# A change to a kernel

A Trainium2 kernel in raw Bass. Each change is traced through the code before it is run; then its result is given, and at the end why.

## The inputs

From the reference program:

~~~python
D_MODEL = 1024
BATCH = 1
SEQ = 256
DEPTH = 2
GRID_W = 64
CTX_LEN = 256
DIFF_HEADS = D_MODEL // 256
DIFF_QK_DIM = 64
DIFF_V_DIM = 2 * DIFF_QK_DIM
DIFF_WIDTH = DIFF_HEADS * DIFF_V_DIM
GLA_HEADS = D_MODEL // 256
GLA_DK = 64
GLA_DV = 128
GLA_WIDTH = GLA_HEADS * GLA_DV
GLA_GATE_RANK = 16
GLA_GATE_NORMALIZER = 16.0
GLA_CHUNK = 64
MIX_WIDTH = DIFF_WIDTH + GLA_WIDTH
Q_BLOCK = 128
ROPE_THETA = 10000.0
D_FF = 2816
N_EXPERTS = 8
TOP_K = 2
N_DENSE = (DEPTH + 1) // 2
N_MOE = DEPTH // 2
N_MOD = 6
EPS = 1e-6
IN_SIZES = (2 * DIFF_HEADS * DIFF_QK_DIM, 2 * DIFF_HEADS * DIFF_QK_DIM, DIFF_WIDTH, GLA_HEADS * GLA_DK, GLA_HEADS * GLA_DK, GLA_WIDTH, GLA_WIDTH, 2 * GLA_GATE_RANK)
IN_OFFSETS = tuple(int(o) for o in np.cumsum(IN_SIZES)[:-1])
N_IN = int(sum(IN_SIZES))
kernel_name = 'hybrid_diffattn_gla_moe_dit_block'
_drawn_inputs = setup_inputs
def setup_inputs(seed: int = 0) -> dict:
    key = jax.random.key(seed)
    ks = jax.random.split(key, 24)
    f32 = jnp.float32
    nrm = lambda k, shape, s: jax.random.normal(k, shape, f32) * s
    gain = lambda k, shape: 1.0 + 0.02 * jax.random.normal(k, shape, f32)
    return {
        'x': nrm(ks[0], (BATCH, SEQ, D_MODEL), 1.0),
        'c': nrm(ks[1], (BATCH, D_MODEL), 1.0),
        'ctx': nrm(ks[2], (BATCH, CTX_LEN, D_MODEL), 1.0),
        'c_ctx': nrm(ks[3], (D_MODEL,), 1.0),
        'w_mod': nrm(ks[4], (DEPTH, D_MODEL, N_MOD * D_MODEL), 0.5 * D_MODEL ** -0.5),
        'b_mod': nrm(ks[5], (DEPTH, N_MOD * D_MODEL), 0.02),
        'g_pre_mix': gain(ks[6], (DEPTH, D_MODEL)),
        'g_post_mix': gain(ks[7], (DEPTH, D_MODEL)),
        'g_pre_ffn': gain(ks[8], (DEPTH, D_MODEL)),
        'g_post_ffn': gain(ks[9], (DEPTH, D_MODEL)),
        'w_in': nrm(ks[10], (DEPTH, D_MODEL, N_IN), D_MODEL ** -0.5),
        'gla_gate_w2': nrm(ks[11], (DEPTH, 2, GLA_GATE_RANK, GLA_HEADS * GLA_DK), GLA_GATE_RANK ** -0.5),
        'gla_gate_b': nrm(ks[12], (DEPTH, 2, GLA_HEADS * GLA_DK), 0.1),
        'diff_lambda': nrm(ks[13], (DEPTH, 4, DIFF_QK_DIM), 0.1),
        'diff_subln': gain(ks[14], (DEPTH, DIFF_V_DIM)),
        'gla_onorm': gain(ks[15], (DEPTH, GLA_DV)),
        'w_out': nrm(ks[16], (DEPTH, MIX_WIDTH, D_MODEL), MIX_WIDTH ** -0.5),
        'ffn_w1': nrm(ks[17], (N_DENSE, D_MODEL, D_FF), D_MODEL ** -0.5),
        'ffn_w3': nrm(ks[18], (N_DENSE, D_MODEL, D_FF), D_MODEL ** -0.5),
        'ffn_w2': nrm(ks[19], (N_DENSE, D_FF, D_MODEL), D_FF ** -0.5),
        'router': nrm(ks[20], (N_MOE, D_MODEL, N_EXPERTS), D_MODEL ** -0.5),
        'moe_w1': nrm(ks[21], (N_MOE, N_EXPERTS, D_MODEL, D_FF), D_MODEL ** -0.5),
        'moe_w3': nrm(ks[22], (N_MOE, N_EXPERTS, D_MODEL, D_FF), D_MODEL ** -0.5),
        'moe_w2': nrm(ks[23], (N_MOE, N_EXPERTS, D_FF, D_MODEL), D_FF ** -0.5),
    }
def setup_inputs(seed=0):
    import zlib
    import numpy as np
    out = dict(_drawn_inputs(seed))
    spreads = {}
    factors = {'g_pre_mix': 3.208,
     'g_post_mix': 4.336,
     'g_post_ffn': 5.976,
     'diff_lambda': 2.978,
     'diff_subln': 4.358,
     'gla_onorm': 3.93}
    for name, (base, spread) in spreads.items():
        noise = np.random.default_rng([zlib.crc32(name.encode()), seed]).standard_normal(out[name].shape)
        drawn = base * np.exp(spread * noise) if base else spread * noise
        out[name] = __import__('jax').numpy.asarray(drawn.astype(out[name].dtype))
    for name, factor in factors.items():
        out[name] = (out[name] * factor).astype(out[name].dtype)
    return out
~~~

## The kernel

This version passes the check below. Parts that the changes do not touch are left out, as marked.

~~~python
import itertools
from contextlib import ExitStack
import concourse.bass as bass
from concourse import mybir
F32 = mybir.dt.float32
F32R = mybir.dt.float32r
I32 = mybir.dt.int32
ACT = mybir.ActivationFunctionType
ALU = mybir.AluOpType
X_AXIS = mybir.AxisListType.X
P = 128
D_MODEL, CTX, LAT, DEPTH = 1024, 256, 256, 2
T = CTX + LAT
TILES = T // P
KT = D_MODEL // P
HEADS, QK, VD = 4, 64, 128
# ... lines 17 to 19 left out
D_FF = 2816
FT = D_FF // P
EXPERTS = 8
N_MOD = 6
GRID_W = 64
# ... lines 25 to 34 left out
FC = D_FF // 256
# ... lines 36 to 57 left out
C_IDENT, C_TRI, C_UPPER, C_ONES, C_PERM, C_IOTA = 0, 128, 384, 512, 640, 768
C_SELC, C_EPS, C_DESC, C_SUM, N_CONST = 1024, 1026, 1027, 1040, 1048
# ... lines 60 to 62 left out
N_COLS = V_LAYER + DEPTH * V_STRIDE + 4
# ... lines 64 to 88 left out
EXTRA = (2 * LAT - 1) // (P + 1)
PASSES_OF = EXPERTS + EXTRA
RUNS = (range(0, EXPERTS),) + tuple(range(p, p + 1) for p in range(EXPERTS, PASSES_OF))
RAW_RING, W_RING = 5, 4
# ... lines 93 to 99 left out
        for up, _, down in run_steps(passes):
# ... lines 101 to 104 left out
UNIT_LIST = pass_units()
UNIT_AT = {key: m for m, key in enumerate(UNIT_LIST)}
RUN_END = tuple((passes[-1] + 1) * EXPERT_UNITS for passes in RUNS)
def run_last(r):
    return (RUNS[r][-1] + 1) * FC - 1
def unit_of_expert(key):
# ... lines 111 to 116 stand in the diff
    return [(h, t) for t in token_tiles(l, "out") for h in range(HEADS)]
PAIR_ORDER = (0, 2, 1, 3)
def gla_items(l):
# ... lines 120 to 176 left out
BANKS = 8
# ... lines 178 to 180 left out
A_ACTT = 22528
A_GATE = 30720
A_V, A_GV, A_GG, A_GQ, A_GK = 34816, 36864, 38912, 40960, 41984
A_GL, A_GT, A_OD, A_GLRT = 43008, 45056, 47104, 49152
A_CONST = 49664
A_COLS = A_CONST + N_CONST
# ... lines 187 to 189 left out
A_AM = A_GW2
A_STAT = A_AM + 512
A_ROUTE = A_OD + 1024
A_AT, A_ATS, A_SIL = A_V, 46080, 48128
def release_points():
    at = {}
# ... lines 196 to 206 left out
        at[up_unit(j)] = ("job", FILL["GU", 0, j, 1])
    for i in range(DOWN_UNITS):
        at[U["down", 0] + i] = ("tile", 2 * i + 2) if i < DOWN_UNITS - LAST_UNITS else ("job", FILL["D", 0, TILES - 1, 1])
    return at
RELEASE = release_points()
PASSES = ((0, 0), (0, 1), (1, 0))
HALVES = (slice(0, UNIT // 2), slice(UNIT // 2, UNIT))
# ... lines 214 to 219 stand in the diff
        for s in shape[1:]:
            size *= s
        return nc.alloc_sbuf_tensor_at(name, shape, dt, offset=BASE + 4 * offset)
    stat_at = [A_STAT]
# ... lines 224 to 230 left out
    X = at("X", A_X, [P, TILES, D_MODEL])
# ... lines 232 to 265 left out
    const = at("const", A_CONST, [P, N_CONST])
    cols = at("cols", A_COLS, [P, N_COLS])
# ... lines 268 to 279 left out
    xt_hi = at("xt_hi", A_ACTT, [P, 2, KT, P], F32R)
    xt_lo = at("xt_lo", A_ACTT + 2048, [P, 2, KT, P], F32R)
    h2_hi = at("h2_hi", A_ACTT + 4096, [P, 2, D_MODEL], F32R)
    h2_lo = at("h2_lo", A_ACTT + 6144, [P, 2, D_MODEL], F32R)
    h2T_half = [at(f"h2T_half{i}", A_GATE + 2048 * i, [P, KT // 2, LAT]) for i in range(2)]
    y_moe = at("y_moe", A_GQ, [P, 2, D_MODEL])
    e_sil = at("e_sil", A_GL, [P, 2, 256])
    e_act = at("e_act", A_GL + 512, [P, 2, 256])
    sel = at("sel", A_GL + 1024, [P, 2, P], F32R)
    selT = at("selT", A_GL + 1280, [P, 2, 2, P], F32R)
    eT_hi = at("eT_hi", A_GL + 1792, [P, 2, 256], F32R)
    eT_lo = at("eT_lo", A_GL + 2304, [P, 2, 256], F32R)
    route = at("route", A_GL + 2816, [P, 2, 6, PASSES_OF])
    picked = at("picked", A_GL + 2952, [P, 2, 3, EXPERTS])
    rank, one = at("rank", A_GL + 3000, [P, EXPERTS]), at("one", A_GL + 3008, [P, EXPERTS])
    task = at("task", A_GL + 3016, [P, EXTRA])
# ... lines 296 to 301 stand in the diff
    w_hi_more, w_lo_more = at("w_hi_more", A_X, [P, UNIT], F32R), at("w_lo_more", A_GG, [P, UNIT], F32R)
    ssq, std, rstd = stat("ssq", 4), stat("std", 4), stat("rstd", 4)
    y_part = at("y_part", stat_at[0], [P, TILES, OUT_UNITS])
    stat_at[0] += 16
    y_ssq, y_std, y_rstd = stat("y_ssq", 4), stat("y_std", 4), stat("y_rstd", 4)
# ... lines 307 to 314 stand in the diff
    sub_gain = stat("sub_gain", DEPTH)
    row_max, neg_max, row_sum = (at(n, stat_at[0] + 8 * i, [P, 2, 2]) for i, n in
                                 enumerate(("row_max", "neg_max", "row_sum")))
    row_inv = at("row_inv", stat_at[0] + 24, [P, 4, 2])
# ... lines 319 to 323 left out
    psum = nc.alloc_psum_tensor("psum", [P, BANKS, 512], F32)
    ident, ones = const[:, C_IDENT:C_IDENT + P], const[:, C_ONES:C_ONES + P]
# ... lines 326 to 328 left out
    def sem(name):
        if name not in sems:
            sems[name] = nc.alloc_semaphore(name)
        return sems[name]
    loaded, cols_loaded, const_loaded, rope_loaded, gw2_loaded, stored = (
        sem(n) for n in ("loaded", "cols_loaded", "const_loaded", "rope_loaded", "gw2_loaded", "stored"))
# ... lines 335 to 364 left out
    def esem(name):
        return sem(f"e_{name}")
    more_arrived = [sem(f"more_arrived{i}") for i in range(RAW_RING)]
# ... lines 368 to 371 left out
    def raw_place(m):
        return raw_places[m % RAW_RING]
    def w_place(m):
        return hi_places[m % W_RING], lo_places[m % W_RING]
    def wait_used(eng, key):
# ... lines 377 to 382 stand in the diff
        eng.wait_ge(sem("tasks"), 1)
        return eng.value_load(task_i[0:1, k:k + 1], min_val=0, max_val=EXPERTS) > 0
    assert BASE + 4 * stat_at[0] <= nc.sbuf_usable_end, stat_at[0]
    weights, acts = (w_hi, w_lo), (act_hi, act_lo)
    y_mix_of, y_ffn_of, y_moe_of = (lambda t: y_mix[:, t, :]), (lambda t: y_ffn[:, t, :]), (lambda t: y_moe[:, t - 2, :])
    block = ctx.enter_context(nc.Block())
    @block.sync
    def _(sp):
        def load(slot, n):
            sp.dma_start(raw[:, slot, :], units[bass.ds(n, 1)].rearrange("a p n -> (a p) n")).then_inc(arrived[slot], 16)
        for n in range(RING):
            load(n, n)
        def wait_raw_free(n):
            if n in SPLIT_AT:
                sp.wait_ge(lo_ready, SPLIT_AT[n] + 1)
            else:
                sp.wait_ge(filled, RELEASE[n][1])
# ... lines 400 to 403 left out
        def load_more(m, at_expert):
            p, place = unit_of_expert(UNIT_LIST[m])
            sp.dma_start(raw_place(m), units[bass.ds(at_expert(p) * EXPERT_UNITS + (first - EXPERT_UNITS + place), 1)].rearrange(
                "a p n -> (a p) n")).then_inc(more_arrived[m % RAW_RING], 16)
        def wait_split(m):
            sp.wait_ge(esem("w_ready"), m - RAW_RING + 1)
        for m in range(RING):
            wait_raw_free(first + m - RING)
            load_more(m, lambda p: EXPERTS - p)
        sp.wait_ge(filled, FILL["MT", 1, KT - 1])
# ... lines 414 to 422 stand in the diff
            for m in range(RUN_END[k], RUN_END[k] + RAW_RING):
                wait_split(m)
                load_more(m, lambda p: expert)
            with sp.If(run_valid(sp, k)):
# ... lines 427 to 431 left out
            with sp.Else():
                for m in range(RUN_END[k], RUN_END[k] + RAW_RING):
                    sp.wait_ge(more_arrived[m % RAW_RING], 16 * (m // RAW_RING + 1))
        extra_loads(0)
        for n, t in enumerate(token_tiles(1, "out")):
            sp.wait_ge(x_added("ffn", 1, t), 1)
            sp.dma_start(out[0, n * P:(n + 1) * P, :], X[:, t, :]).then_inc(stored, 16)
        sp.wait_ge(stored, 32)
    @block.gpsimd
    def _(pool):
# ... lines 442 to 450 left out
        def select(p):
            chunk = 0 if p < EXPERTS else P
            done = esem("sel") if p < EXPERTS else esem("sel_more")
# ... lines 454 to 464 stand in the diff
                    select(extra)
    @block.scalar
    def _(act):
        split = [0]
        def split_upto(n):
            while split[0] <= min(n, U["moe", 1] - 1):
# ... lines 471 to 476 left out
                for part in HALVES:
                    act.activation(w_hi[:, i % RING, part], raw[:, i % RING, part], ACT.Copy).then_inc(hi_ready, 1)
        def copy_out(key, dst, src, scale=1.0):
            wait_filled(act, key)
            act.activation(dst, src, ACT.Copy, scale=scale).then_inc(emptied[JOBS[key] % BANKS], 1)
        act.dma_start(cols[:, :], cols_in).then_inc(cols_loaded, 16)
        act.dma_start(const[:, :], const_in).then_inc(const_loaded, 16)
        for i, src in enumerate((ctx_in, x_in)):
            act.dma_start(X[:, 2 * i:2 * i + 2, :],
                          src.rearrange("(t p) d -> p t d", p=P)).then_inc(x_loaded[i], 16)
        act.dma_start(wsm[:, :], wsm_in).then_inc(loaded, 16)
        act.dma_start(lam_in_sb[:, :, :, :, :].rearrange("p a b c d -> p (a b c d)"),
                      lam_in.to_broadcast([P, DEPTH * 4 * QK])).then_inc(loaded, 16)
# ... lines 490 to 493 left out
        def mod_step(kind, l, j, ahead=2):
# ... lines 495 to 507 left out
        def mean_square(name, l, stage, tiles, src, junk, wait, some=None):
# ... lines 509 to 751 left out
        for q in range(4):
            key = ("H2", q)
            wait_filled(act, key)
            act.activation(h2_hi[:, q // 2, (q % 2) * 512:(q % 2 + 1) * 512], bank(key), ACT.Copy).then_inc(sem("h2_hi"), 1)
        act.wait_ge(sem("top_gap"), 1)
        act.activation(rt[:, 4:6], rt[:, 4:6], ACT.Exp).then_inc(sem("top_exp"), 1)
        def high(m):
            if m >= len(UNIT_LIST):
                return
            if m >= W_RING:
                wait_used(act, UNIT_LIST[m - W_RING])
            act.wait_ge(more_arrived[m % RAW_RING], 16 * (m // RAW_RING + 1))
# ... lines 764 to 778 stand in the diff
            for h in range(2):
                if h == 0:
                    act.wait_ge(esem("out_half"), p + 1)
                else:
                    wait_used(act, ("down", p * FC + FC - 1))
# ... lines 784 to 815 stand in the diff
                wait_released(act, U["moe", 1] + m - RING)
            else:
                act.wait_ge(sem("xn_mix1"), TILES)
# ... lines 819 to 823 left out
        def finish(p):
            act.activation(std[:, 0:1], eps, ACT.Sqrt).then_inc(sem("root_table"), 1)
            for n in range(4):
                tt, h = divmod(n, 2)
                act.wait_ge(esem("added"), 4 * p + n + 1)
                if n >= 2:
                    act.wait_ge(sem("final_square"), n - 1)
                act.activation(y_junk[:, h * 512:(h + 1) * 512], y_moe[:, tt, h * 512:(h + 1) * 512], ACT.Square,
                               accum_out=y_part[:, 2 + tt, h:h + 1]).then_inc(sem("final_square"), 1)
# ... lines 833 to 848 left out
    def _(dve):
        steps = [0]
        def link(ins):
            steps[0] += 1
            ins.then_inc(sem("dve_step"), 1)
            dve.wait_ge(sem("dve_step"), steps[0])
# ... lines 855 to 881 left out
        def mod_step(kind, l, j, ahead=2):
# ... lines 883 to 977 left out
                        ins = dve.tensor_reduce(row_max[:, b, j:j + 1], bank(("S", l, i, j))[:, 0:keys], X_AXIS, ALU.max)
# ... lines 979 to 1185 left out
        def tokens_low(q):
            key = ("H2", q)
            part = slice((q % 2) * 512, (q % 2 + 1) * 512)
            dve.wait_ge(sem("h2_hi"), q + 1)
# ... lines 1190 to 1205 left out
        dve.sem_inc(sem("routed"), 1)
        tokens_low(2)
        tokens_low(3)
        def low(m):
            if m >= len(UNIT_LIST):
                return
            dve.wait_ge(esem("w_high"), m + 1)
            hi, lo = w_place(m)
# ... lines 1214 to 1223 stand in the diff
                part = slice(h * 512, (h + 1) * 512)
                dve.tensor_tensor(ey_lo[:, part], psum[:, down_bank(p, h), :], ey_hi[:, part].bitcast(F32),
                                  ALU.subtract).then_inc(esem("ey_lo"), 1)
        def added(p, n, bank_of):
            tt, part = n // 2, slice((n % 2) * 512, (n % 2 + 1) * 512)
# ... lines 1229 to 1231 left out
            if p:
                dve.wait_ge(esem("added"), 4 * (p - 1) + n + 1)
            dve.scalar_tensor_tensor(y_moe[:, tt, part], psum[:, bank_of, :], route[:, tt, 5, p:p + 1], y_moe[:, tt, part],
                                     ALU.mult, ALU.add).then_inc(esem("added"), 1)
        def product(g):
# ... lines 1237 to 1243 stand in the diff
            dve.tensor_tensor(eT_lo[:, g % 2, :], psum[:, TURN_BANK, (g % 2) * 256:(g % 2 + 1) * 256],
                              eT_hi[:, g % 2, :].bitcast(F32), ALU.subtract).then_inc(esem("eT_lo"), 1)
        def run(r):
            for up, turned, down in run_steps(RUNS[r]):
                ahead = lambda key: UNIT_AT[key] + W_RING
                p, c = divmod(up, FC) if up is not None else (None, None)
                if up is not None:
                    low(ahead(("up", up, 0)))
                    if c == 2 and 0 < p < EXPERTS:
# ... lines 1253 to 1284 stand in the diff
        low(2)
        low(3)
        run(0)
        def gated_half(n):
            tt, part = n // 2, slice((n % 2) * 512, (n % 2 + 1) * 512)
            dve.wait_ge(sem("final_square"), n + 1)
            dve.tensor_tensor(y_moe[:, tt, part], y_moe[:, tt, part], gate[:, 1, 1, part], ALU.mult).then_inc(
                sem("final_gate"), 1)
        def finish(p):
# ... lines 1294 to 1296 left out
            dve.wait_ge(esem("added"), 4 * p + 4 - 1)
# ... lines 1298 to 1329 left out
    def _(pe):
        def three(dst, lhs, rhs, first, last):
            for n, (a, b) in enumerate(PASSES):
                ins = pe.matmul(dst, lhs(a), rhs(b), start=first and n == 0, stop=last and n == 2)
            return ins
# ... lines 1335 to 1337 left out
        def mod_step(kind, l, j):
            key = (kind, l, j)
            if kind == "mod":
# ... lines 1341 to 1343 left out
                for k in range(KT):
                    group = slice(32 * (k % 4), 32 * (k % 4 + 1))
# ... lines 1346 to 1357 left out
        def gates_on_all(l, w, some):
            pe.wait_ge(sem(f"gate_cols{l}"), 4 * (w + 1))
            for s in some:
                for h in range(2):
                    key = ("GB", l, w, s, h)
                    wait_emptied(pe, key)
                    for k in range(4):
                        column = modc[:, l, 3 * w + 2, 4 * h + k, s:s + 1].to_broadcast([P, P])
# ... lines 1366 to 1448 left out
        def rotate(l):
            for b in range(4):
                key = ("rope", l, b)
                src = qT if b < 2 else kT
# ... lines 1453 to 1496 left out
        def gla(l):
# ... lines 1498 to 1521 left out
            for i in range(len(items) + 1):
# ... lines 1523 to 1535 left out
                if i >= 1:
# ... lines 1537 to 1550 left out
                    parts = [(half, d) for half in range(2) for d in range(2)
# ... lines 1552 to 1558 left out
        def out_projection(l):
            tiles = token_tiles(l, "out")
            pe.wait_ge(sem(f"merged{l}"), 2)
            for f in range(KT):
                key = ("MT", l, f)
                src = od if f < 4 else og
# ... lines 1565 to 1584 left out
        def dense_ffn():
# ... lines 1586 to 1611 left out
            def product(f, t, h):
                s, c0 = (U["down", 0] + f // 2) % RING, (f % 2) * D_MODEL + h * 512
                return three(bank(("D", 0, t, h)), lambda a: ffn_place(a, f)[:, t * P:(t + 1) * P],
                             lambda b: weights[b][:, s, c0:c0 + 512], f == 0, f == FT - 1)
# ... lines 1616 to 1651 left out
        for k in range(KT):
            for tt in range(2):
                wait_copied(pe, ("TT", 1, "ffn", tt, k // 4))
            group = slice(32 * (k % 4), 32 * (k % 4 + 1))
# ... lines 1656 to 1658 left out
        def tokens_back(q):
            key, tt = ("H2", q), q // 2
            wait_emptied(pe, key)
            for k in range(4):
                kk = 4 * (q % 2) + k
                wait_copied(pe, ("TT", 1, "ffn", tt, q % 2))
# ... lines 1665 to 1670 left out
        for tt in range(2):
# ... lines 1672 to 1681 left out
        for field_at, parts in ((0, ((upper, 0),)), (1, ((ones, 0), (upper, 1))), (2, ((ones, 0), (ones, 1)))):
            for n, (lhs, tt) in enumerate(parts):
                ins = pe.matmul(bank(key)[:, field_at * EXPERTS:(field_at + 1) * EXPERTS], lhs, route[:, tt, 3, 0:EXPERTS],
                                start=n == 0, stop=n == len(parts) - 1)
        ins.then_inc(filled, 1)
        wait_copied(pe, ("POS",))
# ... lines 1688 to 1711 stand in the diff
            pe.wait_ge(esem("selT_copy"), min(p + 2, PASSES_OF))
# ... lines 1713 to 1721 stand in the diff
            return w_place(UNIT_AT[key])
# ... lines 1723 to 1749 stand in the diff
                                lambda b: both[b][:, j * D_MODEL + h * 512:j * D_MODEL + (h + 1) * 512],
# ... lines 1751 to 1757 stand in the diff
                    up_chunk(up)
                if turned is not None:
                    turn_chunk(turned)
                if down is not None:
                    down_chunk(down)
                if up is not None:
# ... lines 1764 to 1771 stand in the diff
            for n in range(4):
                scatter(p, n, n)
# ... lines 1774 to 1802 left out
def rope_constants():
# ... lines 1804 to 1807 left out
    place = np.where((feature[:, None] % QK) < QK // 2, token // GRID_W, token % GRID_W).astype(np.float32)
# ... lines 1809 to 1811 left out
def pack(inputs):
# ... lines 1813 to 1824 left out
    in_columns, wide_columns = [0, 256, 512, 768, 1536, 1792], [1024, 2048, 2560]
    for stage, l, i in LOADS:
# ... lines 1827 to 1840 left out
        else:
            e, u = EXPERTS - 1 - i // EXPERT_UNITS, i % EXPERT_UNITS
            if u < 2 * FC:
                c, half = divmod(u, 2)
# ... lines 1845 to 1850 left out
    cols = np.zeros((P, N_COLS), np.float32)
# ... lines 1852 to 1883 left out
~~~

## The check

Each version is built for the chip and then run in the instruction-level simulator with its race detector on. The run must end, and the outputs must be finite and agree with the reference within bounds. A version can fail by a data race, a semaphore race, a deadlock, NaN or inf, wrong values, a read of memory that it has not written, or a refusal by the build. The simulator fills memory that was never written with NaN and refuses most reads of bytes that still belong to an earlier tile.

## Change 1, to the kernel above

~~~diff
--- before.py
+++ after.py
@@ -111,6 +111,9 @@
     p, c = divmod(key[1], FC)
     return p, 2 * c + key[2] if key[0] == "up" else 2 * FC + c
 SELECT_STEP, GATHER_STEP, SCATTER_STEP = 2, 7, 3
+WIDE, MORE = 4, 32
+GROUPS = P // MORE
+WIDE_TURNED = 2
 IN_W = IN_K // 2
 Z_AFTER, G_AFTER = 0, 1
 def attn_items(l):
@@ -214,6 +217,7 @@
 def n_keys(t):
     return CTX if t < CTX // P else T
 TURN_BANK, SCATTER_BANK = 2, 3
+WIDE_UP_BANK = 1
 def build(nc, ctx, units, x_in, ctx_in, const_in, cols_in, wsm_in, gw2_in, lam_in, rope_in, out):
     def at(name, offset, shape, dt=F32):
         size = 1
@@ -296,6 +300,13 @@
     task_i = at("task_i", A_GL + 3024, [P, EXTRA], I32)
     rt = at("rt", A_GL + 3048, [P, 12])
     sel_more = [at(f"sel_more{k}", A_GL + 3064 + 256 * k, [P, 2, P], F32R) for k in range(EXTRA)]
+    score, big, rest, value = (at(n, A_GL + 3832 + 8 * i, [P, EXPERTS]) for i, n in enumerate(("score", "big", "rest", "value")))
+    value_i = at("value_i", A_GL + 3864, [P, EXPERTS], I32)
+    big_cols = at("big_cols", A_GL + 3872, [P, 2, 3, 1])
+    top = at("top", A_GL + 3880, [P, 2])
+    xt_wide, ey_wide = at("xt_wide", A_GATE, [P, KT, MORE]), at("ey_wide", A_GATE + 1024, [P, 512])
+    e_sil_wide, e_act_wide = at("e_sil_wide", A_AM, [P, 2 * MORE]), at("e_act_wide", A_AM + 64, [P, 2, 2 * MORE])
+    eT_wide = at("eT_wide", A_AM + 192, [P, 2, 2 * MORE])
     ey_hi = at("ey_hi", A_OD, [P, D_MODEL], F32R)
     ey_lo = at("ey_lo", A_OD + 1024, [P, D_MODEL], F32R)
     raw_more = [at(f"raw_more{i}", (A_V, A_GV)[i], [P, UNIT]) for i in range(2)]
@@ -307,8 +318,10 @@
     modc = at("modc", stat_at[0], [P, DEPTH, N_MOD, KT, 2])
     stat_at[0] += DEPTH * N_MOD * KT * 2
     c_cols = at("c_cols", stat_at[0], [P, KT, 32])
+    sel_wide = at("sel_wide", stat_at[0], [P, 2, P], F32R)
     stat_at[0] += 32 * KT
     mod_row = at("mod_row", stat_at[0], [P, 256])
+    selT_wide = at("selT_wide", stat_at[0], [P, 2, P])
     stat_at[0] += 256
     od_ssq, od_std, od_rstd = stat("od_ssq", 16), stat("od_std", 16), stat("od_rstd", 16)
     og_ssq, og_std, og_rstd = stat("og_ssq", 16), stat("og_std", 16), stat("og_rstd", 16)
@@ -377,6 +390,12 @@
         eng.wait_ge(esem("w_used"), UNIT_AT[key] + 1)
     def down_bank(p, h):
         return 4 + 2 * (p % 2) + h
+    def up_bank(g):
+        return 0 if g // FC == WIDE else g % 2
+    def gather_bank(p, n):
+        return SCATTER_BANK if p == WIDE + 1 else down_bank(p, n)
+    def more_turned(g):
+        return slice((1 - g % 2) * 256, (1 - g % 2) * 256 + 2 * MORE)
     def select_place(p):
         return sel if p < EXPERTS else sel_more[p - EXPERTS]
     def run_valid(eng, k):
@@ -414,9 +433,17 @@
         load_more(RING, lambda p: EXPERTS - p)
         sp.wait_ge(sem("turned_ffn1"), 4)
         load_more(RING + 1, lambda p: EXPERTS - p)
+        ordered = {0: EXPERTS}
         for m in range(RAW_RING, RUN_END[0]):
             wait_split(m)
-            load_more(m, lambda p: EXPERTS - p)
+            if unit_of_expert(UNIT_LIST[m - RAW_RING])[0] == WIDE:
+                wait_used(sp, UNIT_LIST[m - RAW_RING])
+            p = unit_of_expert(UNIT_LIST[m])[0]
+            if p not in ordered:
+                if p == 1:
+                    sp.wait_ge(sem("ordered"), 1)
+                ordered[p] = sp.value_load(value_i[0:1, p:p + 1], min_val=1, max_val=EXPERTS)
+            load_more(m, lambda p: ordered[p])
         def extra_loads(k):
             sp.wait_ge(sem("tasks"), 1)
             expert = sp.value_load(task_i[0:1, k:k + 1], min_val=0, max_val=EXPERTS)
@@ -454,11 +481,21 @@
             for tt in range(2):
                 pool.tensor_scalar(select_place(p)[:, tt, :], const[:, C_IOTA + chunk:C_IOTA + chunk + P], route[:, tt, 4, p:p + 1],
                                    route[:, tt, 3, p:p + 1], ALU.is_equal, ALU.mult).then_inc(done, 1)
+        def select_wide():
+            for tt in range(2):
+                for j in range(GROUPS):
+                    pool.tensor_scalar(sel_wide[:, tt, j * MORE:(j + 1) * MORE], const[:, C_IOTA + P:C_IOTA + P + MORE],
+                                       route[:, tt, 4, WIDE:WIDE + 1], route[:, tt, 3, WIDE:WIDE + 1], ALU.is_equal,
+                                       ALU.mult).then_inc(esem("wide_sel"), 1)
         pool.wait_ge(sem("routed"), 1)
         select(0)
         for p in range(1, EXPERTS):
             pool.wait_ge(esem("selT"), p)
+            if p == 1:
+                pool.wait_ge(sem("columns_ordered"), 1)
             select(p)
+            if p == WIDE:
+                select_wide()
             if p == 1:
                 pool.wait_ge(sem("tasks"), 1)
                 for extra in range(EXPERTS, PASSES_OF):
@@ -764,15 +801,35 @@
             act.activation(w_place(m)[0], raw_place(m), ACT.Copy).then_inc(esem("w_high"), 1)
         def columns_high(p):
             for n in range(2):
-                act.wait_ge(esem("gathered"), 2 * p + n + 1)
-                act.activation(xt_hi[:, p % 2, 4 * n:4 * n + 4, :],
-                               psum[:, down_bank(p, n), :].rearrange("p (k n) -> p k n", n=P),
-                               ACT.Copy).then_inc(esem("xt_hi"), 1)
+                half_high(p, n)
+            selection_turned(p)
+        def half_high(p, n):
+            act.wait_ge(esem("gathered"), 2 * p + n + 1)
+            act.activation(xt_hi[:, p % 2, 4 * n:4 * n + 4, :],
+                           psum[:, gather_bank(p, n), :].rearrange("p (k n) -> p k n", n=P),
+                           ACT.Copy).then_inc(esem("xt_hi"), 1)
+        def selection_turned(p):
             act.wait_ge(esem("selT"), p + 1)
             if p >= 2:
                 act.wait_ge(esem("scattered"), 4 * (p - 1))
             act.activation(selT[:, p % 2, :, :], psum[:, SCATTER_BANK, 0:256].rearrange("p (t n) -> p t n", t=2),
                            ACT.Copy).then_inc(esem("selT_copy"), 1)
+        def wide_columns():
+            act.wait_ge(esem("wide_gathered"), 1)
+            act.activation(xt_wide[:, :, :], psum[:, SCATTER_BANK, 0:KT * MORE].rearrange("p (k n) -> p k n", n=MORE),
+                           ACT.Copy).then_inc(esem("wide_copied"), 1)
+        def wide_selection_turned():
+            act.wait_ge(esem("wide_gathered"), 2)
+            act.activation(selT_wide[:, :, :], psum[:, SCATTER_BANK, 0:256].rearrange("p (t n) -> p t n", t=2),
+                           ACT.Copy).then_inc(esem("wide_copied"), 1)
+        def wide_output():
+            wait_used(act, ("down", WIDE * FC + FC - 1))
+            act.activation(ey_wide[:, :], psum[:, down_bank(WIDE + 1, 0), :], ACT.Copy).then_inc(esem("wide_copied"), 1)
+        def wide_silu(g):
+            wait_used(act, ("up", g, 1))
+            if g % FC:
+                act.wait_ge(esem("wide_act"), g % FC)
+            act.activation(e_sil_wide[:, :], psum[:, WIDE_UP_BANK, 0:2 * MORE], ACT.Silu).then_inc(esem("wide_sil"), 1)
         def output(p):
             if p:
                 act.wait_ge(esem("scattered"), 4 * p)
@@ -784,32 +841,53 @@
                 act.activation(ey_hi[:, h * 512:(h + 1) * 512], psum[:, down_bank(p, h), :], ACT.Copy).then_inc(
                     esem("ey_hi"), 1)
         def silu(g):
-            wait_used(act, ("up", g, 1))
+            if g // FC == WIDE:
+                act.wait_ge(esem("wide_base"), g % FC + 1)
+            else:
+                wait_used(act, ("up", g, 1))
             if g >= 2:
                 act.wait_ge(esem("act"), g - 1)
-            act.activation(e_sil[:, g % 2, :], psum[:, g % 2, 0:256], ACT.Silu).then_inc(esem("sil"), 1)
+            act.activation(e_sil[:, g % 2, :], psum[:, up_bank(g), 0:256], ACT.Silu).then_inc(esem("sil"), 1)
         def columns_turned(g):
             act.wait_ge(esem("turned"), g + 1)
             if g >= 2:
                 wait_used(act, ("down", g - 2))
             act.activation(eT_hi[:, g % 2, :], psum[:, TURN_BANK, (g % 2) * 256:(g % 2 + 1) * 256],
                            ACT.Copy).then_inc(esem("eT_hi"), 1)
+            if g // FC == WIDE:
+                act.activation(eT_wide[:, g % 2, :], psum[:, TURN_BANK, more_turned(g)],
+                               ACT.Copy).then_inc(esem("wide_copied"), 1)
         def run(r):
             for up, turned, down in run_steps(RUNS[r]):
                 ahead = lambda key: UNIT_AT[key] + W_RING
                 p, c = divmod(up, FC) if up is not None else (None, None)
                 if up is not None:
+                    if p == WIDE + 1 and c == 2:
+                        wide_output()
                     high(ahead(("up", up, 0)))
                     if c == 2 and 0 < p < EXPERTS:
                         output(p - 1)
-                    high(ahead(("up", up, 1)))
-                    silu(up)
+                    if p == WIDE:
+                        silu(up)
+                        wide_silu(up)
+                        high(ahead(("up", up, 1)))
+                    else:
+                        high(ahead(("up", up, 1)))
+                        silu(up)
                 if turned is not None:
                     columns_turned(turned)
                 if down is not None and down != run_last(r):
                     high(ahead(("down", down)))
-                if c == GATHER_STEP and p + 1 < PASSES_OF:
+                if p == WIDE and c in (GATHER_STEP, GATHER_STEP + 1):
+                    half_high(p + 1, c - GATHER_STEP)
+                elif p == WIDE and c == GATHER_STEP + 2:
+                    selection_turned(p + 1)
+                elif c == GATHER_STEP and p + 1 < PASSES_OF:
                     columns_high(p + 1)
+                if p == WIDE - 1 and c == GATHER_STEP + 1:
+                    wide_columns()
+                if p == WIDE - 1 and c == GATHER_STEP + 2:
+                    wide_selection_turned()
             output(RUNS[r][-1])
         for m in range(W_RING):
             if m < RING:
@@ -1214,10 +1292,17 @@
             dve.tensor_tensor(lo, raw_place(m), hi.bitcast(F32), ALU.subtract).then_inc(esem("w_ready"), 1)
         def columns_low(p):
             for n in range(2):
-                dve.wait_ge(esem("xt_hi"), 2 * p + n + 1)
-                dve.tensor_tensor(xt_lo[:, p % 2, 4 * n:4 * n + 4, :],
-                                  psum[:, down_bank(p, n), :].rearrange("p (k n) -> p k n", n=P),
-                                  xt_hi[:, p % 2, 4 * n:4 * n + 4, :].bitcast(F32), ALU.subtract).then_inc(esem("xt_lo"), 1)
+                half_low(p, n)
+        def half_low(p, n):
+            dve.wait_ge(esem("xt_hi"), 2 * p + n + 1)
+            dve.tensor_tensor(xt_lo[:, p % 2, 4 * n:4 * n + 4, :],
+                              psum[:, gather_bank(p, n), :].rearrange("p (k n) -> p k n", n=P),
+                              xt_hi[:, p % 2, 4 * n:4 * n + 4, :].bitcast(F32), ALU.subtract).then_inc(esem("xt_lo"), 1)
+        def wide_product(g):
+            dve.wait_ge(esem("wide_sil"), g % FC + 1)
+            dve.wait_ge(esem("turned"), g - 1)
+            dve.tensor_tensor(e_act_wide[:, g % 2, :], e_sil_wide[:, :], psum[:, WIDE_UP_BANK, 2 * MORE:4 * MORE],
+                              ALU.mult).then_inc(esem("wide_act"), 1)
         def output(p):
             for h in range(2):
                 dve.wait_ge(esem("ey_hi"), 2 * p + h + 1)
@@ -1237,7 +1322,7 @@
             dve.wait_ge(esem("sil"), g + 1)
             if g >= 2:
                 dve.wait_ge(esem("turned"), g - 1)
-            dve.tensor_tensor(e_act[:, g % 2, :], e_sil[:, g % 2, :], psum[:, g % 2, 256:512], ALU.mult).then_inc(
+            dve.tensor_tensor(e_act[:, g % 2, :], e_sil[:, g % 2, :], psum[:, up_bank(g), 256:512], ALU.mult).then_inc(
                 esem("act"), 1)
         def columns_turned(g):
             dve.wait_ge(esem("eT_hi"), g + 1)
@@ -1253,32 +1338,79 @@
                         output(p - 1)
                     if p and SCATTER_STEP < c <= SCATTER_STEP + 4:
                         added(p - 1, c - SCATTER_STEP - 1, SCATTER_BANK)
-                    low(ahead(("up", up, 1)))
-                    product(up)
+                    if p == WIDE:
+                        product(up)
+                        wide_product(up)
+                        low(ahead(("up", up, 1)))
+                    else:
+                        low(ahead(("up", up, 1)))
+                        product(up)
                 if turned is not None:
                     columns_turned(turned)
                 if down is not None and down != run_last(r):
                     low(ahead(("down", down)))
-                if c == GATHER_STEP and p + 1 < PASSES_OF:
+                if p == WIDE and c in (GATHER_STEP, GATHER_STEP + 1):
+                    half_low(p + 1, c - GATHER_STEP)
+                elif p != WIDE and c == GATHER_STEP and p + 1 < PASSES_OF:
                     columns_low(p + 1)
+                if p == 0 and c == 0:
+                    biggest()
+                if p == 0 and c == 1:
+                    columns_ordered()
                 if p == 0 and c == 2:
+                    experts_ordered()
+                if p == 0 and c == 3:
                     ranked()
-                if p == 0 and 3 <= c < 3 + EXTRA:
-                    next_task(c - 3)
-                if p == 0 and c == 3 + EXTRA:
+                if p == 0 and 4 <= c < 4 + EXTRA:
+                    next_task(c - 4)
+                if p == 0 and c == 4 + EXTRA:
                     dve.tensor_copy(task_i[:, :], task[:, :]).then_inc(sem("tasks"), 1)
             output(RUNS[r][-1])
+        descending_once = const[:, C_DESC:C_DESC + EXPERTS]
+        per_column = lambda a: a[:, :].unsqueeze(1).unsqueeze(1).to_broadcast([P, 2, 3, EXPERTS])
+        def biggest():
+            link(dve.memset(big[:, 0:1], 0.0))
+            link(dve.scalar_tensor_tensor(score[:, :], rank[:, :], 16.0, descending_once, ALU.mult, ALU.add))
+            link(dve.tensor_reduce(top[:, 0:1], score[:, 1:EXPERTS], X_AXIS, ALU.max))
+            link(dve.tensor_scalar(big[:, 1:EXPERTS], score[:, 1:EXPERTS], top[:, 0:1], None, ALU.is_equal))
+            link(dve.tensor_scalar(rest[:, :], big[:, :], -1.0, 1.0, ALU.mult, ALU.add))
+        def columns_ordered():
+            cols, column = route[:, :, 3:6, 0:EXPERTS], route[:, :, 3:6, WIDE:WIDE + 1]
+            link(dve.tensor_tensor(picked[:, :, :, :], cols, per_column(big), ALU.mult))
+            link(dve.tensor_reduce(big_cols[:, :, :, :], picked[:, :, :, :], X_AXIS, ALU.add))
+            link(dve.tensor_tensor(picked[:, :, :, :], column.to_broadcast([P, 2, 3, EXPERTS]), per_column(big), ALU.mult))
+            link(dve.tensor_tensor(cols, cols, per_column(rest), ALU.mult))
+            link(dve.tensor_tensor(cols, cols, picked[:, :, :, :], ALU.add))
+            link(dve.tensor_copy(column, big_cols[:, :, :, :]))
+            dve.sem_inc(sem("columns_ordered"), 1)
+        def experts_ordered():
+            link(dve.tensor_tensor(score[:, :], big[:, :], descending_once, ALU.mult))
+            link(dve.tensor_tensor(value[:, :], rest[:, :], descending_once, ALU.mult))
+            link(dve.scalar_tensor_tensor(value[:, :], big[:, :], float(EXPERTS - WIDE), value[:, :], ALU.mult, ALU.add))
+            link(dve.tensor_reduce(value[:, WIDE:WIDE + 1], score[:, :], X_AXIS, ALU.add))
+            dve.tensor_copy(value_i[:, :], value[:, :]).then_inc(sem("ordered"), 1)
         def ranked():
+            at_wide = rank[:, WIDE:WIDE + 1]
+            link(dve.tensor_tensor(score[:, :], rank[:, :], big[:, :], ALU.mult))
+            link(dve.tensor_reduce(top[:, 0:1], score[:, :], X_AXIS, ALU.add))
+            link(dve.tensor_scalar(top[:, 1:2], at_wide, 0.0, None, ALU.add))
+            link(dve.tensor_tensor(rank[:, :], rank[:, :], rest[:, :], ALU.mult))
+            link(dve.scalar_tensor_tensor(rank[:, :], big[:, :], top[:, 1:2], rank[:, :], ALU.mult, ALU.add))
             link(dve.tensor_scalar(rank[:, :], rank[:, :], float(P), None, ALU.is_gt))
-            link(dve.tensor_tensor(rank[:, :], rank[:, :], const[:, C_DESC:C_DESC + EXPERTS], ALU.mult))
+            link(dve.tensor_scalar(at_wide, top[:, 0:1], float(P + MORE), None, ALU.is_gt))
+            link(dve.tensor_tensor(rank[:, :], rank[:, :], descending_once, ALU.mult))
         def next_task(k):
-            link(dve.tensor_reduce(task[:, k:k + 1], rank[:, :], X_AXIS, ALU.max))
-            link(dve.scalar_tensor_tensor(one[:, :], rank[:, :], task[:, k:k + 1], rank[:, :], ALU.is_equal, ALU.mult))
+            link(dve.tensor_reduce(top[:, 0:1], rank[:, :], X_AXIS, ALU.max))
+            link(dve.scalar_tensor_tensor(one[:, :], rank[:, :], top[:, 0:1], rank[:, :], ALU.is_equal, ALU.mult))
             link(dve.tensor_tensor(rank[:, :], rank[:, :], one[:, :], ALU.subtract))
             link(dve.tensor_scalar(one[:, :], one[:, :], 1.0, None, ALU.min))
-            link(dve.tensor_tensor(picked[:, :, :, :], route[:, :, 3:6, 0:EXPERTS],
-                                   one[:, :].unsqueeze(1).unsqueeze(1).to_broadcast([P, 2, 3, EXPERTS]), ALU.mult))
+            link(dve.tensor_tensor(score[:, :], one[:, :], value[:, :], ALU.mult))
+            link(dve.tensor_reduce(task[:, k:k + 1], score[:, :], X_AXIS, ALU.add))
+            link(dve.tensor_tensor(picked[:, :, :, :], route[:, :, 3:6, 0:EXPERTS], per_column(one), ALU.mult))
             link(dve.tensor_reduce(route[:, :, 3:6, EXPERTS + k:EXPERTS + k + 1], picked[:, :, :, :], X_AXIS, ALU.add))
+            place = route[:, :, 4, EXPERTS + k]
+            link(dve.scalar_tensor_tensor(place, one[:, WIDE:WIDE + 1].to_broadcast([P, 2]), -float(MORE), place,
+                                          ALU.mult, ALU.add))
         low(0)
         low(1)
         columns_low(0)
@@ -1688,24 +1820,53 @@
         for q in range(4):
             wait_copied(pe, ("H2", q))
         def gather(p):
-            chosen = select_place(p)
-            if p < EXPERTS:
-                pe.wait_ge(esem("sel"), 2 * p + 2)
-            else:
-                pe.wait_ge(esem("sel_more"), 2 * (p - EXPERTS) + 2)
+            wait_selected(p)
             if p >= 2:
                 pe.wait_ge(esem("ey_lo"), 2 * (p - 1))
             if p >= 2:
                 pe.wait_ge(esem("added"), 4 * (p - 1))
             for n in range(2):
-                for k in range(4 * n, 4 * n + 4):
-                    for i, (tt, src) in enumerate(itertools.product(range(2), (h2_hi, h2_lo))):
-                        ins = pe.matmul(psum[:, down_bank(p, n), (k % 4) * P:(k % 4 + 1) * P],
-                                        src[:, tt, k * P:(k + 1) * P], chosen[:, tt, :], start=i == 0, stop=i == 3)
-                ins.then_inc(esem("gathered"), 1)
+                gather_half(p, n)
+            turn_selection(p)
+        def wait_selected(p):
+            if p < EXPERTS:
+                pe.wait_ge(esem("sel"), 2 * p + 2)
+            else:
+                pe.wait_ge(esem("sel_more"), 2 * (p - EXPERTS) + 2)
+        def gather_half(p, n):
+            for k in range(4 * n, 4 * n + 4):
+                for i, (tt, src) in enumerate(itertools.product(range(2), (h2_hi, h2_lo))):
+                    ins = pe.matmul(psum[:, gather_bank(p, n), (k % 4) * P:(k % 4 + 1) * P],
+                                    src[:, tt, k * P:(k + 1) * P], select_place(p)[:, tt, :], start=i == 0, stop=i == 3)
+            ins.then_inc(esem("gathered"), 1)
+        def turn_selection(p):
             for tt in range(2):
-                ins = pe.transpose(psum[:, SCATTER_BANK, tt * P:(tt + 1) * P], chosen[:, tt, :].bitcast(F32), ident)
+                ins = pe.transpose(psum[:, SCATTER_BANK, tt * P:(tt + 1) * P], select_place(p)[:, tt, :].bitcast(F32), ident)
             ins.then_inc(esem("selT"), 1)
+        def gather_in_wide(n):
+            p = WIDE + 1
+            if n == 0:
+                wait_selected(p)
+                pe.wait_ge(esem("added"), 4 * WIDE)
+            else:
+                pe.wait_ge(esem("xt_lo"), 2 * p + n)
+            if n < 2:
+                gather_half(p, n)
+            else:
+                turn_selection(p)
+        def wide_gather():
+            pe.wait_ge(esem("wide_sel"), 2 * GROUPS)
+            pe.wait_ge(esem("selT_copy"), WIDE + 1)
+            for k in range(KT):
+                for i, (tt, src) in enumerate(itertools.product(range(2), (h2_hi, h2_lo))):
+                    ins = pe.matmul(psum[:, SCATTER_BANK, k * MORE:(k + 1) * MORE], src[:, tt, k * P:(k + 1) * P],
+                                    sel_wide[:, tt, 0:MORE], start=i == 0, stop=i == 3)
+            ins.then_inc(esem("wide_gathered"), 1)
+        def wide_turn_selection():
+            pe.wait_ge(esem("wide_copied"), 1)
+            for tt in range(2):
+                ins = pe.transpose(psum[:, SCATTER_BANK, tt * P:(tt + 1) * P], sel_wide[:, tt, :].bitcast(F32), ident)
+            ins.then_inc(esem("wide_gathered"), 1)
         def scatter(p, n, bank_of):
             tt, h = divmod(n, 2)
             pe.wait_ge(esem("ey_lo"), 2 * p + h + 1)
@@ -1713,9 +1874,15 @@
             before = 4 * p + (n if bank_of == SCATTER_BANK else 0)
             if before:
                 pe.wait_ge(esem("added"), before)
-            for i, src in enumerate((ey_hi, ey_lo)):
-                ins = pe.matmul(psum[:, bank_of, :], selT[:, p % 2, tt, :], src[:, h * 512:(h + 1) * 512],
-                                start=i == 0, stop=i == 1)
+            if p == WIDE - 1:
+                pe.wait_ge(esem("wide_copied"), WIDE_TURNED)
+            parts = [(selT[:, p % 2, tt, :], src[:, h * 512:(h + 1) * 512]) for src in (ey_hi, ey_lo)]
+            if p == WIDE:
+                pe.wait_ge(esem("wide_copied"), WIDE_TURNED + FC + 1)
+                half = slice(2 * MORE * h, 2 * MORE * (h + 1))
+                parts = [(selT_wide[half, tt, :], ey_wide[half, :])] + parts
+            for i, (lhs, src) in enumerate(parts):
+                ins = pe.matmul(psum[:, bank_of, :], lhs, src, start=i == 0, stop=i == len(parts) - 1)
             ins.then_inc(esem("scattered"), 1)
         def unit_ready(key):
             pe.wait_ge(esem("w_ready"), UNIT_AT[key] + 1)
@@ -1723,27 +1890,54 @@
         def up_chunk(g):
             p, c = divmod(g, FC)
             if g >= 2:
-                pe.wait_ge(esem("act"), g - 1)
+                pe.wait_ge(esem("act"), g if p == WIDE and c else g - 1)
+            if p == WIDE + 1 and c == 0:
+                pe.wait_ge(esem("wide_act"), FC)
             for i in range(2):
                 if c == 0:
                     pe.wait_ge(esem("xt_lo"), 2 * p + i + 1)
                 both = unit_ready(("up", g, i))
                 for k in range(4 * i, 4 * i + 4):
-                    ins = three(psum[:, g % 2, :], lambda a: (xt_hi, xt_lo)[a][:, p % 2, k, :],
+                    ins = three(psum[:, up_bank(g), :], lambda a: (xt_hi, xt_lo)[a][:, p % 2, k, :],
                                 lambda b: both[b][:, (k % 4) * 512:(k % 4 + 1) * 512], k == 0, k == KT - 1)
+                if p == WIDE:
+                    if i == 1:
+                        ins.then_inc(esem("wide_base"), 1)
+                    ins = wide_up(g, i)
                 ins.then_inc(esem("w_used"), 1)
+        def wide_up(g, i):
+            c = g % FC
+            if i == 0:
+                pe.wait_ge(esem("wide_act"), c) if c else pe.wait_ge(esem("act"), g)
+            weight = raw_place(UNIT_AT["up", g, i])
+            for k in range(4 * i, 4 * i + 4):
+                block = weight[:, (k % 4) * 512:(k % 4 + 1) * 512].rearrange("p (g j n) -> p g j n", g=2, j=GROUPS)
+                for j in range(GROUPS):
+                    ins = pe.matmul(psum[MORE * j:MORE * (j + 1), WIDE_UP_BANK, 0:4 * MORE].rearrange("p (g n) -> p g n", g=2),
+                                    xt_wide[:, k, :], block[:, :, j, :], start=k == 0, stop=k == KT - 1)
+            return ins
         def turn_chunk(g):
             pe.wait_ge(esem("act"), g + 1)
             if g:
                 pe.wait_ge(esem("eT_lo"), g)
+            if WIDE * FC < g <= (WIDE + 1) * FC:
+                pe.wait_ge(esem("wide_copied"), WIDE_TURNED + g - WIDE * FC)
             for j in range(2):
                 ins = pe.transpose(psum[:, TURN_BANK, (g % 2) * 256 + j * P:(g % 2) * 256 + (j + 1) * P],
                                    e_act[:, g % 2, j * P:(j + 1) * P], ident)
+            if g // FC == WIDE:
+                pe.wait_ge(esem("wide_act"), g % FC + 1)
+                for j in range(2):
+                    picked_groups = ident.rearrange("p (q j n) -> p q j n", j=2, n=MORE)[:, :, j, :]
+                    ins = pe.matmul(psum[2 * MORE * j:2 * MORE * (j + 1), TURN_BANK, more_turned(g)].rearrange("p (q n) -> p q n", q=2),
+                                    e_act_wide[:, g % 2, :], picked_groups, start=True, stop=True)
             ins.then_inc(esem("turned"), 1)
         def down_chunk(g):
             p, c = divmod(g, FC)
             pe.wait_ge(esem("eT_lo"), g + 1)
             both = unit_ready(("down", g))
+            if p == WIDE + 1 and c == 0:
+                pe.wait_ge(esem("wide_copied"), WIDE_TURNED + FC + 1)
             for h in range(2):
                 for j in range(2):
                     ins = three(psum[:, down_bank(p, h), :], lambda a: (eT_hi, eT_lo)[a][:, g % 2, j * P:(j + 1) * P],
@@ -1751,7 +1945,22 @@
                                 c == 0 and j == 0, c == FC - 1 and j == 1)
                 if c == FC - 1 and h == 0:
                     ins.then_inc(esem("out_half"), 1)
+            if p == WIDE:
+                ins = wide_down(g)
             ins.then_inc(esem("w_used"), 1)
+        def wide_down(g):
+            c = g % FC
+            pe.wait_ge(esem("wide_copied"), WIDE_TURNED + c + 1)
+            if c == 0:
+                pe.wait_ge(esem("ey_lo"), 2 * WIDE)
+            weight = raw_place(UNIT_AT["down", g])
+            for h in range(2):
+                for j in range(2):
+                    group = MORE * (2 * h + j)
+                    ins = pe.matmul(psum[group:group + MORE, down_bank(WIDE + 1, 0), :], eT_wide[:, g % 2, MORE * j:MORE * (j + 1)],
+                                    weight[:, j * D_MODEL + h * 512:j * D_MODEL + (h + 1) * 512],
+                                    start=c == 0, stop=c == FC - 1)
+            return ins
         def run(r):
             for up, turned, down in run_steps(RUNS[r]):
                 if up is not None:
@@ -1764,8 +1973,14 @@
                     p, c = divmod(up, FC)
                     if p and SCATTER_STEP <= c < SCATTER_STEP + 4:
                         scatter(p - 1, c - SCATTER_STEP, SCATTER_BANK)
-                    if c == GATHER_STEP and p + 1 < PASSES_OF:
+                    if p == WIDE and GATHER_STEP <= c < GATHER_STEP + 3:
+                        gather_in_wide(c - GATHER_STEP)
+                    elif c == GATHER_STEP and p + 1 < PASSES_OF:
                         gather(p + 1)
+                    if p == WIDE - 1 and c == GATHER_STEP + 1:
+                        wide_gather()
+                    if p == WIDE - 1 and c == GATHER_STEP + 2:
+                        wide_turn_selection()
         gather(0)
         run(0)
         def finish(p):
~~~

### Trace

1. The hunks, in order.
- Constants WIDE=4, MORE=32, GROUPS=4, WIDE_TURNED=2, WIDE_UP_BANK=1.
- New tiles: score..top at A_GL+3832..3882; `xt_wide`, `ey_wide` in A_GATE; `e_sil_wide`, `e_act_wide`, `eT_wide` in A_AM; `sel_wide` over `c_cols`; `selT_wide` over `mod_row`.
- `up_bank`, `gather_bank`, `more_turned`.
- SP: raw reuse wait, expert order from `value_i`.
- Pool: `select_wide`, wait on `columns_ordered`.
- ACT: half gathers, wide copies, wide silu, reordered WIDE step.
- DVE: `wide_product`, the column swap, tasks one step later.
- PE: wide gather, up, turn, down, scatter.

2. Space. EXTRA = 511//129 = 3, so `sel_more` ends at 3064+768 = 3832, where `score` starts. Four 8-word tiles end at 3864, `value_i` at 3872, `big_cols` at 3878, `top` at 3882; A_OD starts at A_GL+4096. A_AM: 64+128+128 = 320 of 512 words. `sel_wide` is 256 words, as is `c_cols`; `selT_wide` is 256, as is `mod_row`. `xt_wide` takes words 0..255 of A_GATE, `ey_wide` 1024..1535. The later read `gate[:, 1, 1, part]` would lie at 3072..4095 in a [2,2,1024] layout; that declaration is left out. `h2T_half[0]` shares words 0..255, and its work precedes the expert passes. Nothing printed collides.

3. Does the column swap race with Pool? `columns_ordered` rewrites columns 0..7 at p=0, c=1, while `select(0)` reads column 0. DVE has already run `columns_low(0)`, which waits `xt_hi`, then `gathered`, then `sel` >= 2. So `select(0)` is over. `select(1)` waits `columns_ordered`, raised after the last linked write. Closed.

4. Swap values. `score` = 16*rank + descending has one maximum among experts 1..7, and `big` is that one-hot. Columns exchange through `picked` and `big_cols`; if big is 4, the same column returns. `value` becomes 8-e, 4 at the big slot, and the big expert's value at slot 4. `ranked` compares ordinary slots with 128 and slot 4 with 160. A slot-4 extra subtracts 32 from place, so places 160..255 become 128..223 and match the extra chunk. Every dependent DVE operation is linked, as the Trainium skill's VectorE page requires for a statistic that the next operation uses as a scalar.

5. Can Pool wait for ever on `tasks`? They are written at c=7 on DVE. `select(1)` precedes that wait, so `gather(1)` at c=7 has its selections, and DVE passes `columns_low(1)` and reaches the copy. SP waits `ordered` only at the first unit of pass 1; DVE raises it at c=2 of pass 0, long before those units are used. Closed.

6. Raw reuse. PE now reads raw through `raw_place(UNIT_AT["up", g, i])`. SP waits `wait_used(sp, UNIT_LIST[m - RAW_RING])` when that old unit belongs to pass 4, for up and down units alike. ACT's `high(m)` waits use of m-4, and loading m waits use of m-5, so no cycle forms.

7. Wide gather, p=3. At c=7 `gather(4)` fills banks 4, 5 and 3, after `added` >= 12. At c=8 `wide_gather` waits `wide_sel` >= 8 and `selT_copy` >= 5, so bank 3 is free. ACT copies it, `wide_copied`=1. At c=9 the transposes wait for 1, and ACT makes it 2. `scatter(3,...)` waits for 2 before it writes bank 3. `sel_wide` receives all four groups from Pool. Closed.

8. Up chunk, g=44. Base in bank 0 waits `act` >= 43, so product 42 has read it. `wide_up` in bank 1 waits `act` >= 44, so product 43 has read it. For g=45 PE waits `act` >= 45 and `wide_act` >= 1. At g=54 it waits 54 and 10. Pass 5 begins with g=55 in bank 1 and waits `wide_act` >= 11; g=56 in bank 0 waits `act` >= 55. ACT's `silu` waits `wide_base`, then `wide_silu` waits unit use; DVE follows the same order. The four groups write separate 32-partition quadrants, so their start flags do not clear one another, as the Trainium skill's PSUM page has it.

9. Turn. Does the wide half overwrite live data? For g, the base uses half g%2 and the wide 64 columns use the other. PE waits `eT_lo` >= g, so g-1's base half is read. For g=45 it waits `wide_copied` >= 3, and for g=55 it waits 13 = 2+11. Output partition 64j+m and column q*32+n carry feature 128q+64j+m, which matches the slice `MORE * j` and the weight half in `wide_down`.

10. ACT and DVE on TURN_BANK. ACT issues the `eT_hi` copy and then the `eT_wide` copy without a wait. DVE, released by `eT_hi`, reads the base half of bank 2 for `eT_lo`. Nothing orders these two reads, and they share a bank and all quadrants. The Trainium skill's PSUM page says such read/read overlap raises PSUM_COLLISION on the chip. The columns are disjoint and neither access writes, so in terms of bytes there is no conflict. Whether the race detector counts read against read in one bank is not shown by the printed lines. This stays open as a risk.

11. Down. `wide_down` writes bank 6, which pass 3 used. It waits `ey_lo` >= 8, both halves of pass 3. DVE and ACT run `output(3)` at c=2 of pass 4, before their silu and product of that step, so PE is released if down trails up by two, as the placing of `output` suggests; `run_steps` is left out. ACT's `wide_output` is increment 14. Pass 5's first down waits `WIDE_TURNED + FC + 1` = 14 before taking bank 6, and so does `scatter(4,...)`. ACT runs it at the start of c=2, needing only down(54). No cycle.

12. Scatter operands: `selT_wide[half]` and `ey_wide[half]` start at partition 0 or 64, 64 rows each. Contraction adds the two j partial products because `sel_wide` repeats its 32 columns four times. All 128 rows of `ey_wide` are written by quadrant groups.

13. Gather for pass 5 through bank 3. c=7 waits `added` >= 16; c=8 waits `xt_lo` >= 11; c=9 waits 12 and then turns. ACT and DVE take the halves in the same steps. `selT` slot 1 is rewritten after `scattered` >= 16. `scatter(4)` needs `selT_copy` >= 6, given at c=9. Closed.

14. Weighing. The counts, placements and feature orders close, with no finite-value error found. The riskiest new data access is the raw read by PE, closed by `wait_used(sp, ...)`. The one open item is the unordered pair of reads in bank 2 during pass 4; a detector strict about banks would report it as B. It is a read pair with no shared bytes, so a pass is the more likely forecast, with limited confidence.

Verdict before the run: it passes the check (chance of passing: 62 in 100).

### Result

The version failed with a data race.

~~~text
PsumBankConflict: PSUM bank conflict (core 0): DVE READ(psum) and the earlier Activation READ(psum) both use PSUM bank 2, partitions 0-31, and nothing orders them: the earlier instruction is Activation instruction #978 and engine DVE is only synchronized with Activation instructions through #977.
Prior Instruction I-5617 : ACT Activation out=[dt.float32@eT_wide_135_set:[[128, 128], [1, 64]]] in=[dt.float32@psum_set+1280:[[4096, 128], [1, 64]], 0, 1, 0] func=ActivationFunctionType.Copy  update:S[e_wide_copied]++1
Current Instruction I-9332 : DVE TensorTensor wait:S[e_eT_hi]>=45 out=[dt.float32r@eT_lo_113_set:[[512, 128], [1, 256]]] in=[dt.float32@psum_set+1024:[[4096, 128], [1, 256]], dt.float32@eT_hi_112_set:[[512, 128], [1, 256]]] op=AluOpType.subtract  update:S[e_eT_lo]++1
~~~

## Trying a fix

Step 10 found it: Activation #978 is the `eT_wide` copy for g=44, and DVE's subtraction, released by `e_eT_hi>=45`, is ordered only through #977. DVE must also wait for `wide_copied`, at `WIDE_TURNED + g % FC + 1`, before reading bank 2; no other printed pair has this slip.

~~~diff
--- before.py
+++ after.py
@@ -1327,4 +1327,6 @@
         def columns_turned(g):
             dve.wait_ge(esem("eT_hi"), g + 1)
+            if g // FC == WIDE:
+                dve.wait_ge(esem("wide_copied"), WIDE_TURNED + g % FC + 1)
             dve.tensor_tensor(eT_lo[:, g % 2, :], psum[:, TURN_BANK, (g % 2) * 256:(g % 2 + 1) * 256],
                               eT_hi[:, g % 2, :].bitcast(F32), ALU.subtract).then_inc(esem("eT_lo"), 1)
~~~

The count is 3 for g=44 and 13 for g=54, exactly after each `eT_wide` copy, so the two reads of bank 2 are ordered. ACT issues that copy straight after the `eT_hi` copy without a wait on DVE, so no cycle arises. `wide_output` supplies 14 only later. The remaining risk is a fault from later in pass 4 or in the extra passes, which the first stop hid, or wrong values; a pass is still likelier. Chance of passing: 77 in 100.

The patched version passed the check.

The run confirms that, with the added wait, the check reports nothing further, in pass 4 or later; the patched version was not run on a chip. The patch cures the fault, since the wait puts DVE's `eT_lo` read behind ACT's `eT_wide` copy in every chunk of pass 4. It gives up only the overlap of those two instructions and keeps the whole change.

## Why change 1 failed

The rule, stated by both the message and the PSUM page of the Trainium skill: two engines may not access one bank and quadrant unordered, reads against reads included. Before the change ACT read bank 2 once per chunk, in the copy that raises `eT_hi`, so DVE's wait covered it. On a chip an actual overlap would raise PSUM_COLLISION and mostly corrupt the reads, by that page; that this pair overlaps there is not run.

The trace in hindsight. Step 10 found the exact pair, and cited the page that calls it a collision, then let it go: "Whether the race detector counts read against read in one bank is not shown by the printed lines." Step 14 ranked it as "a read pair with no shared bytes", and so forecast a pass. The assumption was that shared bytes decide. The PSUM page says that two reads collide even on disjoint columns of one bank and quadrant, so the pair was a fault before the run, and a check with a race detector gave reason to forecast a failure. The order is missing on every schedule, since DVE's link to ACT is raised one instruction early.

Step 9's PE waits order the turning writes but do not order ACT's `eT_wide` copy against DVE's `eT_lo` read of the same chunk. The patched version passed with that one order added, so the rest of the change held under the check.

To carry over. When a change adds a PSUM access after the instruction whose semaphore releases another engine, check that the new access is ordered, one way or the other, against that engine's accesses to the same bank and quadrant, even when both only read and their columns are disjoint.
